# A change to a kernel

A Trainium2 kernel in raw Bass. Each change is traced through the code before it is run; then its result is given, and at the end why.

## The inputs

From the reference program:

~~~python
D_MODEL = 1024
BATCH = 1
SEQ = 2048
DEPTH = 1
DEC_BATCH = 1
DEC_SEQ = 32
PAST_LEN = 4096
CHUNK = 64
Q_BLOCK = 2 * CHUNK
HEAD_DIM = 64
D_R = D_MODEL // 2
D_F = D_MODEL - D_R
D_MIX = D_R + D_F
RWKV_HEADS = D_R // HEAD_DIM
FOX_HEADS = D_F // HEAD_DIM
DECAY_LORA = 64
A_LORA = 64
G_LORA = 128
RWKV_COLS = 3 * D_R + DECAY_LORA + A_LORA + G_LORA
FOX_COLS = 3 * D_F + FOX_HEADS + D_F
IN_COLS = RWKV_COLS + FOX_COLS
SHIFT = 2
N_EXPERTS = 32
N_GROUPS = 4
EXPERTS_PER_GROUP = N_EXPERTS // N_GROUPS
TOP_K = 2
D_EXPERT = D_MODEL // 2
MOE_BLOCK = 128
ALPHA = (2 * DEPTH) ** 0.25
BETA = (8 * DEPTH) ** -0.25
FORGET_BIAS = 3.0
LN_EPS = 1e-5
GN_EPS = 64e-5
QK_EPS = 1e-6
SCALE = HEAD_DIM ** -0.5
kernel_name = 'hybrid_rwkv7_fox_grouped_moe_stream_step'
~~~

The reference program's inputs, by name, type and shape:

~~~text
x_prompt: float32 [1, 2048, 1024]
x_sample: float32 [1, 32, 1024]
cache_fox_k: float32 [1, 1, 4096, 8, 64]
cache_fox_v: float32 [1, 1, 4096, 8, 64]
cache_fox_logf: float32 [1, 1, 4096, 8]
state_rwkv: float32 [1, 1, 8, 64, 64]
state_rwkv_shift: float32 [1, 1, 1, 1792]
w_in: float32 [1, 1024, 3848]
rwkv_mu: float32 [1, 1792]
rwkv_w0: float32 [1, 512]
rwkv_w2: float32 [1, 64, 512]
rwkv_a0: float32 [1, 512]
rwkv_a2: float32 [1, 64, 512]
rwkv_g2: float32 [1, 128, 512]
rwkv_k_k: float32 [1, 512]
rwkv_k_a: float32 [1, 512]
rwkv_r_k: float32 [1, 8, 64]
rwkv_lnx_w: float32 [1, 512]
rwkv_lnx_b: float32 [1, 512]
fox_b_f: float32 [1, 8]
fox_q_g: float32 [1, 64]
fox_k_g: float32 [1, 64]
w_out: float32 [1, 1024, 1024]
ln1_g: float32 [1, 1024]
ln1_b: float32 [1, 1024]
ln2_g: float32 [1, 1024]
ln2_b: float32 [1, 1024]
router_w: float32 [1024, 32]
router_b: float32 [32]
moe_w1: float32 [1, 32, 1024, 512]
moe_w3: float32 [1, 32, 1024, 512]
moe_w2: float32 [1, 32, 512, 1024]
~~~

## The kernel

This version passes the check below. Parts that the changes do not touch are left out, as marked.

~~~python
from contextlib import ExitStack
import concourse.bass as bass
from concourse import mybir
F32 = mybir.dt.float32
I32 = mybir.dt.int32
U32 = mybir.dt.uint32
ALU = mybir.AluOpType
ACT = mybir.ActivationFunctionType
AX_X = mybir.AxisListType.X
P = 128
D = 1024
KD = D // P
# ... lines 13 to 15 left out
NT = SEQ // P
TILES = NT + 1
ROWS = TILES * P
# ... lines 19 to 26 left out
EXPERTS = 32
# ... lines 28 to 52 left out
    def after(self, name, t):
        return self.sem, (t + self.ahead) * len(self.names) + self.names.index(name) + 1
def hold(eng, sem):
    eng.sem_inc(sem, 1)
def begin_stores(eng, stored, per_tile=16):
# ... lines 58 to 61 left out
        for slot in (0, 1):
            tile(2 * j + slot, slot, j)
    tile(NT, 0, NT // 2, **last)
def constants(nc, ctx):
# ... lines 66 to 71 left out
    ident, ones, upto, before, after = (sb(n, [P, P]) for n in ("ident", "ones", "upto", "before", "after"))
# ... lines 73 to 75 left out
    sb("expert", [P, TILES, 2])
    sb("logits", [P, TILES, EXPERTS])
    sb("gate", [P, TILES, 2])
    sb("rank", [P, TILES, 2])
    sb("counts", [P, EXPERTS])
    sb("row", [P, TILES, 2], I32)
# ... lines 82 to 95 left out
    with nc.Block() as block:
        @block.gpsimd
        def _(pool):
# ... lines 99 to 102 left out
            for out, back, op, col, row, base, fill in shapes:
                count = step(pool.memset(out[:, :], back))
                if op is not None:
# ... lines 106 to 120 left out
def fox_projection(nc, io, keep):
    with ExitStack() as ctx:
        def sb(name, shape, dt=F32):
            return ctx.enter_context(nc.sbuf_tensor(name, shape, dt))
        def sem(name):
            return ctx.enter_context(nc.semaphore(name))
        psum = [ctx.enter_context(nc.psum_tensor(f"fp{b}", [P, 512], F32)) for b in range(8)]
        X, Q, K, V, G, S, T = psum[0:2], psum[2], psum[3], psum[4], psum[5], psum[6], psum[7]
# ... lines 129 to 148 left out
        weights_loaded = sem("f_weights_loaded")
# ... lines 150 to 166 left out
        def _(sp):
# ... lines 168 to 170 left out
            with nc.allow_non_contiguous_dma(reason="small rows for all partitions"):
                sp.dma_start(bf[:, :], io["fox_b_f"].broadcast_to([P, HEADS])).then_inc(weights_loaded, 16)
                sp.dma_start(qg[:, :], io["fox_q_g"].broadcast_to([P, DH])).then_inc(weights_loaded, 16)
                sp.dma_start(kg[:, :], io["fox_k_g"].broadcast_to([P, DH])).then_inc(weights_loaded, 16)
# ... lines 175 to 300 left out
        def _(eng):
# ... lines 302 to 304 left out
            eng.wait_ge(weights_loaded, 48)
# ... lines 306 to 359 left out
C = 64
LEVELS = 6
def rwkv(nc, io, keep):
    semaphores = []
    with ExitStack() as ctx:
        def sb(name, shape, dt=F32):
            return ctx.enter_context(nc.sbuf_tensor(name, shape, dt))
# ... lines 367 to 408 left out
        weights_loaded = sem("r_weights_loaded")
# ... lines 410 to 473 left out
        def _(sp):
# ... lines 475 to 480 left out
            with nc.allow_non_contiguous_dma(reason="vectors of parameters, channels in rows"):
# ... lines 482 to 487 left out
                for dst, src in loads:
                    sp.dma_start(dst, src).then_inc(weights_loaded, 16)
# ... lines 490 to 578 left out
        def _(eng):
# ... lines 580 to 680 left out
            def prepare(u, slot, turn_no):
# ... lines 682 to 686 left out
                eng.wait_ge(weights_loaded, 16 * 11)
# ... lines 688 to 694 left out
            def turned_products(t, n):
# ... lines 696 to 701 left out
                lo = C // 2 if n == LEVELS else 0
                for e, c, p in CROSSED:
                    h = half_of(c)
                    mm = eng.matmul(CA[h, e, p * C + lo:(p + 1) * C], mab[h, e, p, :], XT[h, e, p, lo:C], start=True, stop=True)
                mm.then_inc(*pe.done(f"t{n}"))
            def products(t, n):
# ... lines 708 to 712 left out
                lo = C // 2 if n == LEVELS else 0
                for e, c, p in CROSSED:
                    h = half_of(c)
                    mm = eng.matmul(CB[h, e, p * C + lo:(p + 1) * C], X[h, e, p, :], t1[h, e, p, lo:C], start=True, stop=True)
# ... lines 717 to 867 left out
        def _(eng):
# ... lines 869 to 918 left out
            def prepare(u, s, j):
                project(u, "l")
                eng.wait_ge(weights_loaded, 16 * 11)
# ... lines 922 to 983 left out
        def _(eng):
# ... lines 985 to 994 left out
                eng.tensor_copy(earlier[h, 0, :], keep["before"][h, h])
                eng.tensor_copy(earlier[h, 1, :], keep["upto"][h, h])
                eng.tensor_copy(later[h, :], keep["after"][h, h])
            eng.memset(cum[:, :, 0:1], 0.0)
            eng.memset(st[:, :, :], 0.0)
            eng.wait_ge(weights_loaded, 16 * 11)
# ... lines 1001 to 1119 left out
            def merged(t, n):
                def each(m, lo):
                    return m.unsqueeze(1).unsqueeze(1).broadcast_to([P, 2, PAIRS, C - lo])
                lo = C // 2 if n == LEVELS else 0
                eng.wait_ge(*pe.after(f"u{n}", t))
                hold(eng, held)
                eng.copy_predicated(XT[:, :, :, lo:C], each(mask[:, 1, n - 1, lo:C], lo), eight(CB)[:, :, :, lo:C])\
# ... lines 1127 to 1236 left out
def fox_prompt(nc, io, keep):
    with ExitStack() as ctx:
        def sb(name, shape, dt=F32):
            return ctx.enter_context(nc.sbuf_tensor(name, shape, dt))
        def sem(name):
            return ctx.enter_context(nc.semaphore(name))
# ... lines 1243 to 1248 left out
        score = [[ctx.enter_context(nc.psum_tensor(f"a_score{c}{e}", [P, 512], F32)) for e in (0, 1)] for c in (0, 1)]
# ... lines 1250 to 1423 left out
        def _(eng):
            ident = keep["ident"][:, :]
            def scores(j, group):
                par = j % 2
                for t, c, m in group:
# ... lines 1429 to 1431 left out
                    for e in (0, 1):
# ... lines 1433 to 1435 left out
                        eng.matmul(score[n % 2][e][:, 0:m], pair_input(par, QUERY, t * P, P)[rows, :],
# ... lines 1437 to 1488 left out
        def _(eng):
            def exponent(j, t, e, h):
# ... lines 1491 to 1496 left out
                if prev is not None:
# ... lines 1498 to 1508 left out
        def _(eng):
            def reduce(j, group):
                par = j % 2
                for t, c, m in group:
# ... lines 1513 to 1517 left out
                    if c == 0:
                        eng.wait_ge((early_loaded if (t + 1) * P <= LATE else late_loaded)[par], 64 * (j // 2 + 1))
                        if prev is not None:
# ... lines 1521 to 1523 left out
                    for what, at, width in (("plain", 0, plain), ("diag", plain, P)):
                        if not width or (what == "diag" and not last):
                            continue
                        for e in (0, 1):
# ... lines 1528 to 1535 left out
                            eng.tensor_tensor_reduce(
                                out=cols(b, tt, e, a, width), in0=score[n % 2][e][:, at:at + width],
# ... lines 1538 to 1577 left out
def load_rows(sp, io, keep, t, slot, x_src, rows=P):
# ... lines 1579 to 1583 left out
def fox_sample(nc, io, keep):
# ... lines 1585 to 1591 left out
    with ExitStack() as ctx:
        def sb(name, shape, dt=F32):
            return ctx.enter_context(nc.sbuf_tensor(name, shape, dt))
        def sem(name):
            return ctx.enter_context(nc.semaphore(name))
        turned = [ctx.enter_context(nc.psum_tensor(f"c_turned{a}", [P, 512], F32)) for a in range(PAIRS)]
        score = [[ctx.enter_context(nc.psum_tensor(f"c_score{s}{g}", [P, 512], F32)) for g in (0, 1)] for s in (0, 1)]
# ... lines 1599 to 1615 left out
        pT, on = kT[:, 0, 0:3, :], kT[:, 1, 0, 0:P].rearrange("p (g d) -> p g d", g=2)
# ... lines 1617 to 1691 left out
        def _(eng):
# ... lines 1693 to 1704 left out
            def tails(b):
# ... lines 1706 to 1710 left out
                for g in (0, 1):
                    for n in range(BT):
                        eng.matmul(score[b % 2][g][:, n * P:(n + 1) * P], gates[:, b * BT + n, g, :], keep["after"][:, :],
                                   start=(n == 0), stop=False)
            def scores(b):
                if b == 0:
                    eng.wait_ge(queries_placed, 1)
                for a in range(PAIRS):
                    eng.wait_ge(*copied(b, a))
                    half = slice(a % 2 * DH, (a % 2 + 1) * DH)
                    mm = eng.matmul(score[b % 2][a // 2][half, :], qbd[:, a, :], kT[:, b % 2, a, :], start=False, stop=True)
                    if a % 2 == 1:
                        mm.then_inc(scored, 1)
            def new_scores():
                eng.wait_ge(reduced, 2 * (BATCHES - 1))
                eng.wait_ge(made, 6)
                for g in (0, 1):
                    out = score[BATCHES % 2][g]
# ... lines 1729 to 1735 left out
            for h in range(HEADS):
                mm = eng.matmul(score[1][0][0:CT, h:h + 1], lf[:, :, h], keep["ones"][:, 0:1], start=True, stop=True)
# ... lines 1738 to 1741 left out
            for g in (0, 1):
                mm = eng.matmul(score[1][1][:, g * CT:(g + 1) * CT],
# ... lines 1744 to 1767 left out
            def values(d):
                eng.wait_ge(p_copied, d + 1)
                for i, n in enumerate(p_copied_all[d]):
# ... lines 1771 to 1777 left out
                    for h in range(HEADS):
                        g, s = divmod(h, HG)
                        at = i * 256 + g * P + s * NEW
                        mm = eng.matmul(score[1][g][s * NEW:(s + 1) * NEW, 0:DH], pT[0:w, d % 3, at:at + NEW],
# ... lines 1782 to 1816 left out
        def _(eng):
# ... lines 1818 to 1825 left out
            eng.tensor_copy(tot[:, :, :].rearrange("n g (s i) -> n (g s) i", s=HG),
                            score[1][0][0:CT, 0:HEADS].unsqueeze(2).broadcast_to([CT, HEADS, NEW])).then_inc(tot_copied, 1)
# ... lines 1828 to 1835 left out
            eng.tensor_copy(cum[:, :, :], score[1][1][:, 0:2 * CT].rearrange("p (g n) -> p g n", g=2)).then_inc(cum_copied, 1)
            eng.wait_ge(cum_copied, 1)
            for b in range(BATCHES + 1):
                if b + 1 < BATCHES:
                    copies(b + 1)
                for g in (0, 1):
                    eng.wait_ge(scored, 2 * b + g + 1)
                    if b < BATCHES:
                        eng.tensor_tensor_reduce(
                            out=z[:, g, b * 512:(b + 1) * 512].rearrange("p (n t) -> p n t", n=BT),
                            in0=score[b % 2][g][:, :].rearrange("p (n t) -> p n t", n=BT),
                            in1=cum[:, g, b * BT:(b + 1) * BT].unsqueeze(2).broadcast_to([P, BT, P]), scale=-1.0, scalar=3.0e38,
                            op0=ALU.add, op1=ALU.min, accum_out=low[:, g, b:b + 1]).then_inc(reduced, 1)
                    else:
                        eng.tensor_tensor_reduce(
                            out=z[:, g, PAST:KEYS], in0=score[b % 2][g][:, 0:NEW], in1=zeros[:, :], scale=-1.0, scalar=3.0e38,
# ... lines 1852 to 1866 left out
            for g in (0, 1):
                eng.tensor_scalar(on[:, g, :], score[1][g][:, 0:DH], inv[:, g:g + 1], None, ALU.mult).then_inc(scaled, 1)
# ... lines 1869 to 1906 left out
    eng.indirect_dma_start(out=keep["e_x"][:, s, :], out_offset=None, in_=io["h"][:, :],
                           in_offset=bass.IndirectOffsetOnAxis(ap=index, axis=0),
                           bounds_check=ROWS - 1, oob_is_err=False).then_inc(keep["e_x_loaded"][s], 16)
def mix(nc, io, keep):
    with ExitStack() as ctx:
        def sb(name, shape, dt=F32):
            return ctx.enter_context(nc.sbuf_tensor(name, shape, dt))
        def sem(name):
            return ctx.enter_context(nc.semaphore(name))
        FT = ctx.enter_context(nc.psum_tensor("m_FT", [P, 512], F32))
        M = [[ctx.enter_context(nc.psum_tensor(f"m_M{s}{b}", [P, 512], F32)) for b in range(2)] for s in range(2)]
        HT = [ctx.enter_context(nc.psum_tensor(f"m_HT{b}", [P, 512], F32)) for b in range(2)]
        SC = ctx.enter_context(nc.psum_tensor("m_SC", [P, 512], F32))
        w = keep["shared"]
        rw = sb("m_rw", [P, KD, EXPERTS])
        gain, offset = sb("m_gain", [P, D]), sb("m_offset", [P, D])
# ... lines 1923 to 1929 left out
        ROUTED = [(0, 5), (5, 10), (10, 14), (14, NT), (NT, TILES)]
        LAST = len(ROUTED) - 1
        rb = sb("t_rb", [P, EXPERTS])
        score, sel, selm, gm, both, rank, base = (sb("t_" + n, [P, TILES, EXPERTS]) for n in (
            "score", "sel", "selm", "gm", "both", "rank", "base"))
        top = sb("t_top", [P, TILES, GROUPS, 8])
        gs, gbest, ebest = (sb("t_" + n, [P, TILES, 8]) for n in ("gs", "gbest", "ebest"))
        gidx, eidx = sb("t_gidx", [P, TILES, 8], U32), sb("t_eidx", [P, TILES, 8], U32)
        gid, gsum, ginv = (sb("t_" + n, [P, TILES]) for n in ("gid", "gsum", "ginv"))
        pick = sb("t_pick", [P, TILES, 2, EXPERTS])
        prod = sb("t_prod", [P, TILES, 2, EXPERTS])
        graw = sb("t_graw", [P, TILES, 2])
        COUNTS = [(SC, 2 * EXPERTS, 8 * EXPERTS)] * 3 + [(M[1][0], 0, 8 * EXPERTS), (M[1][1], 0, 8 * EXPERTS)]
        N2 = 2 * TILES
# ... lines 1944 to 1959 left out
        weights_loaded = sem("m_weights_loaded")
# ... lines 1961 to 1965 left out
        steps, chosen, based, picked, counted = (sem("t_" + n) for n in ("steps", "chosen", "based", "picked", "counted"))
        numbered, ends_known, blocks_turned = sem("d_numbered"), sem("d_ends_known"), sem("d_blocks_turned")
        blocks_known, marked, placed = sem("d_blocks_known"), sem("d_marked"), sem("d_placed")
        sums_copied, frames_summed, frames_known = sem("d_sums_copied"), sem("d_frames_summed"), sem("d_frames_known")
        fpe = Steps(sem("m_turned_pe_steps"), ["fT"])
        mpe = Steps(sem("m_product_pe_steps"), ["m"])
        mact = Steps(sem("m_product_act_steps"), ["fT"])
        mdve = Steps(sem("m_product_dve_steps"), ["f"])
        pe = Steps(sem("m_pe_steps"), ["hT0", "hT1", "score"])
        sact = Steps(sem("m_std_act_steps"), ["std"])
        act = Steps(sem("m_act_steps"), ["hT0", "hT1", "score"])
        dve = Steps(sem("m_dve_steps"), ["z0", "z1", "stats", "mv", "eps", "rstd", "norm", "gain", "out"])
        block = ctx.enter_context(nc.Block())
        @block.sync
        def _(sp):
            begin_stores(sp, stored)
            def store(t):
                sp.wait_ge(*dve.after("out", t))
                sp.dma_start(io["h"][t * P:(t + 1) * P, :], h[:, t % 2, :]).then_inc(stored[t % 2], 16)
            with nc.allow_non_contiguous_dma(reason="small rows for all partitions"):
                sp.dma_start(rw[:, :, :], io["router_w"].rearrange("(c p) n -> p c n", p=P)).then_inc(weights_loaded, 16)
                sp.dma_start(gain[:, :], io["ln1_g"].broadcast_to([P, D])).then_inc(weights_loaded, 16)
                sp.dma_start(offset[:, :], io["ln1_b"].broadcast_to([P, D])).then_inc(weights_loaded, 16)
                sp.dma_start(rb[:, :], io["router_b"].unsqueeze(0).broadcast_to([P, EXPERTS])).then_inc(bias_loaded, 16)
            for t in range(2, TILES):
                sp.wait_ge(*dve.after("z1", t - 2))
                if t < NT:
                    load_rows(sp, io, keep, t, t % 2, io["x_prompt"][0, t * P:(t + 1) * P, :])
                else:
                    sp.wait_ge(rows_padded, 1)
                    load_rows(sp, io, keep, t, t % 2, io["x_sample"][0], NEW)
                store(t - 2)
            store(NT - 1)
            store(NT)
            first_row, second_row = expert_loads(sp, io, keep)
            sp.wait_ge(blocks_known, 1)
            hold(sp, keep["e_sp_held"])
            first_row(0, 0, "w1")
            second_row(0, "w1")
            first_row(0, 0, "w3")
            second_row(0, "w3")
            sp.wait_ge(stored[0], 16 * (NT // 2 + 2))
            sp.wait_ge(stored[1], 16 * (NT // 2 + 1))
        @block.gpsimd
        def _(eng):
            eng.memset(keep["fy"][NEW:2 * NEW, NT, :], 0.0).then_inc(rest_zeroed, 1)
            eng.memset(keep["fy"][DH:P, NT, :], 0.0).then_inc(rest_zeroed, 1)
            eng.wait_ge(rest_zeroed, 2)
            eng.memset(gs[:, :, :], FAR).then_inc(padded, 1)
            eng.wait_ge(padded, 1)
            eng.iota(count_i[:, :], pattern=[[1, P]], base=0, channel_multiplier=0).then_inc(numbered, 1)
            eng.wait_ge(numbered, 1)
            eng.iota(frame_i[:, :], pattern=[[P, TILES], [0, 2]], base=0, channel_multiplier=1).then_inc(numbered, 1)
            eng.wait_ge(numbered, 2)
            eng.iota(col_i[:, :], pattern=[[-1, 2]], base=0, channel_multiplier=1).then_inc(numbered, 1)
            eng.wait_ge(numbered, 3)
            eng.tensor_copy(count[:, :], count_i[:, :]).then_inc(numbered, 1)
            eng.wait_ge(numbered, 4)
            eng.tensor_copy(frame[:, :], frame_i[:, :]).then_inc(numbered, 1)
            eng.wait_ge(numbered, 5)
            eng.tensor_copy(col[:, :], col_i[:, :]).then_inc(numbered, 1)
            eng.wait_ge(numbered, 6)
            eng.memset(frame[NEW:2 * NEW, 2 * NT:N2], 0.0).then_inc(numbered, 1)
            eng.wait_ge(numbered, 7)
            eng.memset(frame[DH:P, 2 * NT:N2], 0.0).then_inc(numbered, 1)
            eng.wait_ge(numbered, 8)
            eng.wait_ge(*dve.after("z1", NT - 2))
            eng.memset(x[0], 0.0).then_inc(rows_padded, 1)
            eng.wait_ge(stored[0], 16 * (NT // 2 + 2))
            eng.wait_ge(stored[1], 16 * (NT // 2 + 1))
            eng.wait_ge(frames_known, 1)
            for s in (0, 1):
                gather_frames(eng, io, keep, s, keep["frame_of"][:, s:s + 1])
        @block.tensor
        def _(eng):
            fpe.begin(eng)
            mpe.begin(eng)
            pe.begin(eng)
            ident = keep["ident"][:, :]
            def turn_f(t):
                eng.wait_ge(*mdve.after("f", t))
                eng.wait_ge(*mact.after("fT", t - 1))
# ... lines 2048 to 2054 stand in the diff
                for c in range(PAIRS):
# ... lines 2056 to 2061 stand in the diff
                        mm = eng.matmul(M[slot][half][:, :], fT[:, c, :],
                                        w[1][:, c, half * 512:(half + 1) * 512], start=False, stop=(c == PAIRS - 1))
                mm.then_inc(*mpe.done("m"))
            def turn_h(t):
                eng.wait_ge(*dve.after("out", t))
                for half in (0, 1):
                    eng.wait_ge(*act.after(f"hT{half}", t - 1))
                    for k in range(4):
                        c = 4 * half + k
                        mm = eng.transpose(HT[half][:, k * P:(k + 1) * P], h[:, t % 2, c * P:(c + 1) * P], ident)
                    mm.then_inc(*pe.done(f"hT{half}"))
            def scores(t):
# ... lines 2074 to 2080 stand in the diff
                mm.then_inc(*pe.done("score"))
            def ranks(n):
                lo, hi = ROUTED[n]
# ... lines 2084 to 2090 stand in the diff
                eng.matmul(bank[:, at_total:at_total + m], keep["ones"][0:rows, :], rhs, start=True, stop=True)
# ... lines 2092 to 2112 stand in the diff
            eng.matmul(info_row[0:1, 0:P], be[:, 0:1], ident, start=True, stop=True)
            eng.matmul(info_row[0:1, P:2 * P], fresh[:, :], ident, start=True, stop=True)
            eng.matmul(info_row[0:1, 2 * P:3 * P], fresh[:, :], keep["upto"][:, :], start=True, stop=True)\
               .then_inc(blocks_turned, 1)
            for n, (a, b) in enumerate(PIECES):
                eng.wait_ge(marked, n + 1)
                for m in range(a, b):
                    on = slice(m % 2 * HALF_ROWS, (m % 2 + 1) * HALF_ROWS)
                    mm = eng.matmul(frames[on, 0:HALF_BLOCKS], in_row[:, m, :], in_block[:, m, :],
                                    start=(m < 2), stop=(m >= N2 - 2))
            mm.then_inc(placed, 1)
            eng.wait_ge(sums_copied, 1)
            eng.matmul(frames_back[0:HALF_ROWS, 0:BLOCKS], stack[:, :], sums[:, 0:BLOCKS], start=True, stop=True)
            eng.matmul(frames_back[HALF_ROWS:P, 0:BLOCKS], stack[:, :], sums[:, BLOCKS:HALF_BLOCKS], start=True, stop=True)\
               .then_inc(frames_summed, 1)
        @block.scalar
        def _(eng):
            mact.begin(eng)
            sact.begin(eng)
            act.begin(eng)
            def copy_f(t):
                eng.wait_ge(*fpe.after("fT", t))
                eng.wait_ge(*mpe.after("m", t - 1))
                eng.copy(fT[:, :, :], FT[:, :].rearrange("p (a t) -> p a t", a=PAIRS)).then_inc(*mact.done("fT"))
            def deviation(t):
                eng.wait_ge(*dve.after("eps", t))
                eng.activation(std[:, :], mv[:, 2:3], ACT.Sqrt).then_inc(*sact.done("std"))
            def copy_h(t):
                for half in (0, 1):
                    eng.wait_ge(*pe.after(f"hT{half}", t))
                    eng.wait_ge(*pe.after("score", t - 1))
                    eng.copy(hT[:, 4 * half:4 * half + 4, :], HT[half][:, :].rearrange("p (a t) -> p a t", a=4))\
                       .then_inc(*act.done(f"hT{half}"))
            def copy_score(t):
                eng.wait_ge(*pe.after("score", t))
                eng.copy(keep["logits"][:, t, :], SC[:, 0:EXPERTS]).then_inc(*act.done("score"))
                for lo, hi in ROUTED:
                    if t == hi - 1:
                        eng.wait_ge(*act.after("score", t))
# ... lines 2152 to 2165 stand in the diff
            mdve.begin(eng)
            dve.begin(eng)
            eng.wait_ge(rest_zeroed, 2)
            count_of = [0]
            def at(ins):
                count_of[0] += 1
                ins.then_inc(steps, 1)
                eng.wait_ge(steps, count_of[0])
            def gate_f(t):
                eng.wait_ge(loaded[t % 2], 48 * (t // 2 + 1))
                eng.wait_ge(*fpe.after("fT", t - 1))
                eng.tensor_tensor(f[:, :].unsqueeze(1), keep["fy"][:, t:t + 1, :], og[t % 2].unsqueeze(1),
                                  ALU.mult).then_inc(*mdve.done("f"))
            def tile(t):
                slot = t % 2
                eng.wait_ge(*mpe.after("m", t))
                eng.wait_ge(*dve.after("out", t - 1))
                for half in (0, 1):
                    c = slice(half * 512, (half + 1) * 512)
                    eng.scalar_tensor_tensor(out=z[:, c], in0=x[slot][:, c], scalar=ALPHA, in1=M[slot][half][:, :],
                                             op0=ALU.mult, op1=ALU.add).then_inc(*dve.done(f"z{half}"))
                eng.wait_ge(*dve.after("z1", t))
                eng.wait_ge(stored[slot], 16 * (t // 2 + 1))
                eng.wait_ge(*pe.after("hT1", t - 1))
                normalise(eng, dve, held, sact.after("std", t), z[:, :], stats, mv, std[:, :], t)
                eng.wait_ge(*dve.after("norm", t))
                eng.tensor_tensor(z[:, :], z[:, :], gain[:, :], ALU.mult).then_inc(*dve.done("gain"))
                eng.wait_ge(*dve.after("gain", t))
                eng.tensor_tensor(h[:, slot, :], z[:, :], offset[:, :], ALU.add).then_inc(*dve.done("out"))
            def prepare():
                eng.wait_ge(bias_loaded, 16)
                eng.wait_ge(padded, 1)
                eng.wait_ge(numbered, 8)
                at(eng.tensor_tensor(stack[:, :], keep["ident"][:, 0:HALF_ROWS], keep["ident"][:, HALF_ROWS:P], ALU.add))
                at(eng.memset(clear[:, 0:1], 0.0))
                at(eng.tensor_tensor(clear[:, 1:2], keep["ident"][:, 0:1], keep["ident"][:, BLOCKS:BLOCKS + 1], ALU.add))
                at(eng.tensor_scalar(clear[:, 1:2], clear[:, 1:2], 2.0 * EXPERTS, None, ALU.mult))
                eng.memset(base[:, 0, :], 0.0).then_inc(based, 1)
            def choose(n):
                lo, hi = ROUTED[n]
                g, m = slice(lo, hi), hi - lo
                def over(ap, rest):
                    return ap.unsqueeze(2).broadcast_to([P, m, rest])
                def row(ap):
                    return ap.unsqueeze(1).broadcast_to([P, m, EXPERTS])
                def maxima(done, values, best, index):
                    for t in range(lo, hi):
                        eng.max(out=best[:, t, :], in_=values[:, t, :]).then_inc(chosen, 1)
                    eng.wait_ge(chosen, done + m)
                    for t in range(lo, hi):
                        eng.max_index(out=index[:, t, :], in_max=best[:, t, :], in_values=values[:, t, :])\
                           .then_inc(chosen, 1)
                    eng.wait_ge(chosen, done + 2 * m)
                eng.wait_ge(scored, n + 1)
                at(eng.tensor_tensor(sel[:, g, :], score[:, g, :], row(rb[:, :]), ALU.add))
                for t in range(lo, hi):
                    for k in range(GROUPS):
                        ins = eng.max(out=top[:, t, k, :], in_=sel[:, t, k * PER_GROUP:(k + 1) * PER_GROUP])
                    ins.then_inc(chosen, 1)
                eng.wait_ge(chosen, 5 * lo + m)
                at(eng.tensor_tensor(gs[:, g, 0:GROUPS].unsqueeze(3), top[:, g, :, 0:1], top[:, g, :, 1:2], ALU.add))
                maxima(5 * lo + m, gs, gbest, gidx)
                at(eng.tensor_copy(gid[:, g], gidx[:, g, 0:1].rearrange("p t o -> p (t o)")))
                at(eng.tensor_tensor(gm[:, g, :], row(keep["group_of"][:, :]), over(gid[:, g], EXPERTS), ALU.is_equal))
                at(eng.tensor_scalar(selm[:, g, :], gm[:, g, :], -FAR, FAR, ALU.mult, ALU.add))
                at(eng.tensor_tensor(gm[:, g, :], gm[:, g, :], sel[:, g, :], ALU.mult))
                at(eng.tensor_tensor(selm[:, g, :], selm[:, g, :], gm[:, g, :], ALU.add))
                maxima(5 * lo + 3 * m, selm, ebest, eidx)
                at(eng.tensor_copy(keep["expert"][:, g, :], eidx[:, g, 0:2]))
                for i in (0, 1):
                    at(eng.tensor_tensor(pick[:, g, i, :], row(keep["expert_id"][:, :]),
                                         keep["expert"][:, g, i:i + 1].broadcast_to([P, m, EXPERTS]), ALU.is_equal))
                eng.tensor_tensor(both[:, g, :], pick[:, g, 0, :], pick[:, g, 1, :], ALU.add).then_inc(picked, 1)
            def gates(lo, hi):
                g = slice(lo, hi)
                for i in (0, 1):
                    at(eng.tensor_tensor(prod[:, g, i, :], pick[:, g, i, :], score[:, g, :], ALU.mult))
                at(eng.tensor_reduce(graw[:, g, :], prod[:, g, :, :], AX_X, ALU.add))
                at(eng.tensor_tensor(gsum[:, g].unsqueeze(2), graw[:, g, 0:1], graw[:, g, 1:2], ALU.add))
                at(eng.reciprocal(ginv[:, g], gsum[:, g]))
                at(eng.tensor_tensor(keep["gate"][:, g, :], graw[:, g, :],
                                     ginv[:, g].unsqueeze(2).broadcast_to([P, hi - lo, 2]), ALU.mult))
            def bases(n):
                lo, hi = ROUTED[n]
# ... lines 2250 to 2256 stand in the diff
                    following = base[:, t + 1, :] if t < NT else keep["counts"][:, :]
                    eng.tensor_tensor(following, base[:, t, :], total, ALU.add).then_inc(based, 1)
                if n < LAST:
                    earlier(n)
            def earlier(n):
                lo, hi = ROUTED[n]
                bank, at_before, at_total = COUNTS[n]
                eng.wait_ge(based, hi + 1)
                eng.tensor_tensor(rank[:, lo:hi, :].rearrange("p t e -> p (t e)"),
                                  bank[:, at_before:at_before + (hi - lo) * EXPERTS],
                                  base[:, lo:hi, :].rearrange("p t e -> p (t e)"), ALU.add).then_inc(counted, 1)
            def places(lo, hi):
                g, c = slice(lo, hi), slice(2 * lo, 2 * hi)
                k = 2 * (hi - lo)
                for i in (0, 1):
                    at(eng.tensor_tensor(prod[:, g, i, :], pick[:, g, i, :], rank[:, g, :], ALU.mult))
                at(eng.tensor_reduce(keep["rank"][:, g, :], prod[:, g, :, :], AX_X, ALU.add))
                at(eng.tensor_copy(rank_i[:, c], keep["rank"][:, g, :].rearrange("p n i -> p (n i)")))
                at(eng.tensor_scalar(part_i[:, 0, c], rank_i[:, c], 6, None, ALU.arith_shift_right))
                at(eng.tensor_scalar(part_i[:, 1, c], rank_i[:, c], HALF_ROWS - 1, None, ALU.bitwise_and))
                at(eng.tensor_copy(part[:, :, c], part_i[:, :, c]))
                at(eng.tensor_tensor(in_row[:, c, :], count[:, 0:HALF_ROWS].unsqueeze(1).broadcast_to([P, k, HALF_ROWS]),
                                     part[:, 1, c].unsqueeze(2).broadcast_to([P, k, HALF_ROWS]), ALU.is_equal))
                at(eng.tensor_tensor(in_row[:, c, :], in_row[:, c, :],
                                     frame[:, c].unsqueeze(2).broadcast_to([P, k, HALF_ROWS]), ALU.mult))
            def behind(t):
# ... lines 2283 to 2293 stand in the diff
            gate_f(0)
            gate_f(1)
            for t in range(TILES):
                tile(t)
                if t + 2 < TILES:
# ... lines 2299 to 2305 stand in the diff
            choose(LAST)
            bases(LAST - 1)
            bases(LAST)
            eng.wait_ge(based, TILES + 1)
            at(eng.tensor_scalar(ci[:, :], keep["counts"][:, :], float(HALF_ROWS - 1), None, ALU.add))
            at(eng.tensor_scalar(ci[:, :], ci[:, :], 6, None, ALU.arith_shift_right))
            at(eng.tensor_copy(nb[:, :], ci[:, :]))
            at(eng.tensor_tensor_scan(out=end[:, :], data0=keep["ones"][:, 0:EXPERTS], data1=nb[:, :], initial=0.0,
                                      op0=ALU.mult, op1=ALU.add))
            at(eng.tensor_tensor(cmp[:, :, :], end[:, :].unsqueeze(1).broadcast_to([P, 2, EXPERTS]),
                                 col[:, :].unsqueeze(2).broadcast_to([P, 2, EXPERTS]), ALU.is_le))
            at(eng.tensor_reduce(be[:, :], cmp[:, :, :], AX_X, ALU.add))
            at(eng.scalar_tensor_tensor(out=be[:, :], in0=be[:, :], scalar=float(EXPERTS - 1), in1=clear[:, :],
                                        op0=ALU.min, op1=ALU.add))
            eng.tensor_tensor(fresh[:, :], be[:, 0:1], be[:, 1:2], ALU.not_equal).then_inc(ends_known, 1)
            at(eng.tensor_tensor(first[:, :], end[:, :], nb[:, :], ALU.subtract))
            at(eng.tensor_tensor(eq[:, :, :], pick[:, :, :, :].rearrange("p t i e -> p (t i) e"),
                                 first[:, :].unsqueeze(1).broadcast_to([P, N2, EXPERTS]), ALU.mult))
            eng.wait_ge(blocks_turned, 1)
            at(eng.tensor_copy(keep["block_info"][:, :, :],
                               info_row[0:1, 0:3 * P].rearrange("o (i b) -> o i b", i=3)[:, :, 0:HALF_BLOCKS]))
            eng.tensor_scalar(keep["block_info"][:, 2, :], keep["block_info"][:, 2, :], 1, None, ALU.bitwise_and)\
               .then_inc(blocks_known, 1)
            at(eng.tensor_reduce(half_block[:, :], eq[:, :, :], AX_X, ALU.add))
            eng.wait_ge(counted, LAST)
            earlier(LAST)
            eng.wait_ge(counted, LAST + 1)
            places(ROUTED[LAST - 1][0], TILES)
            at(eng.tensor_tensor(half_block[:, :], half_block[:, :], part[:, 0, :], ALU.add))
            for a, b in PIECES:
                eng.tensor_tensor(in_block[:, a:b, :], count[:, 0:HALF_BLOCKS].unsqueeze(1).broadcast_to([P, b - a, HALF_BLOCKS]),
                                  half_block[:, a:b].unsqueeze(2).broadcast_to([P, b - a, HALF_BLOCKS]), ALU.is_equal)\
                   .then_inc(marked, 1)
            eng.wait_ge(placed, 1)
            eng.tensor_copy(sums[:, :], frames[:, 0:HALF_BLOCKS]).then_inc(sums_copied, 1)
            eng.wait_ge(frames_summed, 1)
            eng.tensor_copy(keep["frame_of"][:, :], frames_back[:, 0:BLOCKS]).then_inc(frames_known, 1)
            at(eng.tensor_scalar(second[:, :], half_block[:, :], float(BLOCKS), None, ALU.is_ge))
            at(eng.scalar_tensor_tensor(out=half_block[:, :], in0=half_block[:, :], scalar=float(P), in1=part[:, 1, :],
                                        op0=ALU.mult, op1=ALU.add))
            at(eng.scalar_tensor_tensor(out=keep["row"][:, :, :].rearrange("p n i -> p (n i)"), in0=second[:, :],
                                        scalar=float(HALF_ROWS - BLOCKS * P), in1=half_block[:, :],
                                        op0=ALU.mult, op1=ALU.add))
            gates(ROUTED[LAST - 1][0], TILES)
def experts(nc, io, keep):
    with ExitStack() as ctx:
        def sb(name, shape, dt=F32):
            return ctx.enter_context(nc.sbuf_tensor(name, shape, dt))
        def sem(name):
            return ctx.enter_context(nc.semaphore(name))
        KE = DE // P
        XT = [ctx.enter_context(nc.psum_tensor(f"e_XT{b}", [P, 512], F32)) for b in range(2)]
        H1 = ctx.enter_context(nc.psum_tensor("e_H1", [P, 512], F32))
        H3 = ctx.enter_context(nc.psum_tensor("e_H3", [P, 512], F32))
        GT = ctx.enter_context(nc.psum_tensor("e_GT", [P, 512], F32))
        Y = [ctx.enter_context(nc.psum_tensor(f"e_Y{b}", [P, 512], F32)) for b in range(2)]
        w2 = sb("e_w2", [P, 3, KE, D])
        first_of, second_of = keep["e_first"], keep["e_second"]
        first_of["w2"], second_of["w2"] = w2[:, 0:2, :, :], w2[:, 2, :, :]
        upper, lower = slice(0, HALF_ROWS), slice(HALF_ROWS, P)
        idx = sb("e_idx", [P, 2], I32)
        x = keep["e_x"]
        xT = sb("e_xT", [P, 2, KD, P])
        a = sb("e_a", [P, DE])
        g = sb("e_g", [P, DE])
        gT = sb("e_gT", [P, KE, P])
        y = sb("e_y", [P, 2, D])
        first_loaded, second_loaded = keep["e_first_loaded"], keep["e_second_loaded"]
        pool = Steps(sem("e_pool_steps"), ["idx"])
        x_loaded = keep["e_x_loaded"]
        stored = [sem(f"e_stored{s}") for s in (0, 1)]
        held, sp_held = sem("e_pool_held"), keep["e_sp_held"]
        xpe = Steps(sem("e_x_pe_steps"), ["xT0", "xT1"], ahead=2)
        xact = Steps(sem("e_x_act_steps"), ["xT0"])
        xdve = Steps(sem("e_x_dve_steps"), ["xT1"])
        pe = Steps(sem("e_pe_steps"), ["h1", "h3"])
        act = Steps(sem("e_act_steps"), ["a"])
        dve = Steps(sem("e_dve_steps"), ["g"])
        ype = Steps(sem("e_y_pe_steps"), ["gT", "y0", "y1"])
        yact = Steps(sem("e_y_act_steps"), ["y0"])
# ... lines 2386 to 2438 left out
        def _(eng):
# ... lines 2440 to 2455 left out
            def product(name, b, s, j, place):
                w, out = {"h1": "w1", "h3": "w3"}[name], {"h1": H1, "h3": H3}[name]
                for k in range(KD):
                    on, off = k == 0, k == KD - 1
                    eng.matmul(out[lower, :], xT[:, s, k, lower], second_of[w][:, k, :], start=on, stop=off)
                    mm = eng.matmul(out[upper, :], xT[:, s, k, upper], first_of[w][:, bass.ds(place, 1), k, :], start=on, stop=off)
                mm.then_inc(*pe.done(name))
# ... lines 2463 to 2479 left out
            def body(b, s, j, first=False, following=True):
# ... lines 2481 to 2485 left out
                product("h1", b, s, j, place)
# ... lines 2487 to 2490 left out
                product("h3", b, s, j, place)
# ... lines 2492 to 2561 left out
def combine(nc, io, keep):
    with ExitStack() as ctx:
        def sb(name, shape, dt=F32):
            return ctx.enter_context(nc.sbuf_tensor(name, shape, dt))
        def sem(name):
            return ctx.enter_context(nc.semaphore(name))
# ... lines 2568 to 2576 left out
        weights_loaded = sem("z_weights_loaded")
# ... lines 2578 to 2592 left out
        def _(sp):
# ... lines 2594 to 2606 left out
            sp.dma_start(gain[:, :], io["ln2_g"].broadcast_to([P, D])).then_inc(weights_loaded, 16)
            sp.dma_start(offset[:, :], io["ln2_b"].broadcast_to([P, D])).then_inc(weights_loaded, 16)
            load(2)
            load(3)
            for t in range(TILES):
                if t + SLOTS < TILES:
                    load(t + SLOTS)
                store(t)
            for s in range(SLOTS):
                sp.wait_ge(stored[s], 16 * len(range(s, TILES, SLOTS)))
        @block.gpsimd
        def _(eng):
# ... lines 2619 to 2630 left out
            eng.wait_ge(weights_loaded, 32)
            for t in range(TILES):
                s, _ = turn(t)
                if t + SLOTS < TILES:
# ... lines 2635 to 2638 left out
        def _(eng):
            pe.begin(eng)
            eng.wait_ge(scaled_made, 1)
            for t in range(TILES):
# ... lines 2643 to 2656 left out
        def _(eng):
# ... lines 2658 to 2675 left out
            for t in range(TILES):
                s, _ = turn(t)
                if t + 2 < TILES:
# ... lines 2679 to 2683 left out
        def _(eng):
# ... lines 2685 to 2687 left out
            eng.wait_ge(weights_loaded, 32)
# ... lines 2689 to 2696 left out
            for t in range(TILES):
# ... lines 2698 to 2711 left out
def build(nc, io):
    with ExitStack() as ctx:
        keep = constants(nc, ctx)
        io["xT"] = nc.dram_tensor("scratch_xT", (TILES, P, D), F32, kind="Internal").ap()
# ... lines 2716 to 2720 left out
        with ExitStack() as inner:
# ... lines 2722 to 2727 left out
            keep["fy"] = inner.enter_context(nc.sbuf_tensor("fy", [P, TILES, DG], F32))
# ... lines 2729 to 2734 left out
            keep["e_first"] = {"w1": keep["fy"][:, 0:NT, :].rearrange("p (s k) n -> p s k n", s=2),
                               "w3": inner.enter_context(nc.sbuf_tensor("e_w3", [P, 2, KD, DE], F32))[:, :, :, :]}
# ... lines 2737 to 2779 left out
~~~

## The check

Each version is built for the chip and then run in the instruction-level simulator with its race detector on. The run must end, and the outputs must be finite and agree with the reference within bounds. A version can fail by a data race, a semaphore race, a deadlock, NaN or inf, wrong values, a read of memory that it has not written, or a refusal by the build. The simulator fills memory that was never written with NaN and refuses most reads of bytes that still belong to an earlier tile. The race detector takes semaphore waits and drains, with what follows from them, as order. Queue order serves between TensorE's matmuls and transposes, except in the row-tile case below; on another engine it does not order a compute instruction's write after an earlier compute instruction's read, whatever the distance. It also counts as data races, when nothing orders them, two engines on one PSUM bank and 32-partition quadrant, reads included; two matmuls from different row tiles of one tiling mode into one bank and quadrant; and two Pool instructions in which different Q7 cores both read or both write the same 16 partitions, the cores being counted from each operand's start partition. A wait on an engine's compute instruction covers its earlier compute instructions. Most reads of SBUF or PSUM bytes last written under another tensor's name are refused, padding included.

## Change 1, to the kernel above

~~~diff
--- before.py
+++ after.py
@@ -2048,7 +2048,7 @@
                 for a in range(PAIRS):
                     mm = eng.transpose(FT[:, a * P:(a + 1) * P], f[:, a * P:(a + 1) * P], ident)
                 mm.then_inc(*fpe.done("fT"))
-            def product(t):
+            def product_of_ry(t):
                 slot = t % 2
                 if t >= 2:
                     eng.wait_ge(*dve.after("z1", t - 2))
@@ -2056,6 +2056,8 @@
                     for half in (0, 1):
                         eng.matmul(M[slot][half][:, :], ry[slot][:, c, :], w[0][:, c, half * 512:(half + 1) * 512],
                                    start=(c == 0), stop=False)
+            def product_of_f(t):
+                slot = t % 2
                 eng.wait_ge(*mact.after("fT", t))
                 for c in range(PAIRS):
                     for half in (0, 1):
@@ -2074,7 +2076,7 @@
                 eng.wait_ge(*act.after("hT1", t))
                 eng.wait_ge(*act.after("score", t - 1))
                 for n, (lo, hi) in enumerate(ROUTED):
-                    if COUNTS[n][0] is SC and t == min(hi + 2, NT):
+                    if COUNTS[n][0] is SC and t == hi + 1:
                         eng.wait_ge(counted, n + 1)
                 for c in range(KD):
                     mm = eng.matmul(SC[:, 0:EXPERTS], hT[:, c, :], rw[:, c, :], start=(c == 0), stop=(c == KD - 1))
@@ -2084,7 +2086,7 @@
                 bank, at_before, at_total = COUNTS[n]
                 eng.wait_ge(picked, n + 1)
                 if bank is SC:
-                    eng.wait_ge(*act.after("score", hi + 1))
+                    eng.wait_ge(*act.after("score", hi))
                 m = (hi - lo) * EXPERTS
                 rows = NEW if lo == NT else P
                 rhs = both[0:rows, lo:hi, :].rearrange("p t e -> p (t e)")
@@ -2092,21 +2094,22 @@
                 eng.matmul(bank[:, at_before:at_before + m], keep["before"][0:rows, :], rhs, start=True, stop=True)\
                    .then_inc(ranked, 1)
             eng.wait_ge(keep["w_out_loaded"], 32)
-            turn_f(0)
-            product(0)
+            for t in (0, 1):
+                turn_f(t)
+                product_of_ry(t)
+                product_of_f(t)
             eng.wait_ge(weights_loaded, 48)
-            turn_f(1)
-            product(1)
             for t in range(TILES):
                 turn_h(t)
                 if t + 2 < TILES:
                     turn_f(t + 2)
+                    product_of_ry(t + 2)
                 scores(t)
                 for n, (lo, hi) in enumerate(ROUTED):
-                    if COUNTS[n][0] is SC and t == hi + 1:
+                    if COUNTS[n][0] is SC and t == hi:
                         ranks(n)
                 if t + 2 < TILES:
-                    product(t + 2)
+                    product_of_f(t + 2)
             ranks(LAST - 1)
             ranks(LAST)
             eng.wait_ge(ends_known, 1)
@@ -2152,14 +2155,13 @@
                         eng.activation(score[:, lo:hi, :], keep["logits"][:, lo:hi, :], ACT.Sigmoid).then_inc(scored, 1)
             copy_f(0)
             copy_f(1)
+            deviation(0)
             for t in range(TILES):
-                if t < NT:
-                    deviation(t)
                 copy_h(t)
                 if t + 2 < TILES:
                     copy_f(t + 2)
-                if t == NT - 1:
-                    deviation(NT)
+                if t + 1 < TILES:
+                    deviation(t + 1)
                 copy_score(t)
         @block.vector
         def _(eng):
@@ -2250,7 +2252,7 @@
                 bank, at_before, at_total = COUNTS[n]
                 eng.wait_ge(ranked, n + 1)
                 if bank is SC:
-                    eng.wait_ge(*act.after("score", min(hi + 1, NT)))
+                    eng.wait_ge(*act.after("score", hi))
                 for t in range(lo, hi):
                     eng.wait_ge(based, t + 1)
                     total = bank[:, at_total + (t - lo) * EXPERTS:at_total + (t - lo + 1) * EXPERTS]
@@ -2283,11 +2285,11 @@
                 if t == 0:
                     prepare()
                 for n, (lo, hi) in enumerate(ROUTED[:LAST - 1]):
-                    if t == hi + 2 and t < NT:
-                        eng.wait_ge(counted, n)
+                    if t == hi + 1:
                         bases(n)
-                        eng.wait_ge(counted, n + 1)
-                        places(lo, hi)
+                        if n < LAST - 2:
+                            eng.wait_ge(counted, n + 1)
+                            places(lo, hi)
                     if t == hi:
                         choose(n)
                         gates(lo, hi)
@@ -2299,7 +2301,6 @@
                     gate_f(t + 2)
                 if t < NT:
                     behind(t)
-            bases(LAST - 2)
             choose(LAST - 1)
             eng.wait_ge(counted, LAST - 1)
             places(*ROUTED[LAST - 2])
~~~

### Trace

1. Hunks in order.
- `product` splits into `product_of_ry` and `product_of_f` (banks M[slot][0..1], `ry`, `fT`).
- `scores` waits `counted` at `t == hi + 1` instead of `min(hi + 2, NT)`.
- `ranks` waits for score copy `hi` instead of `hi + 1`.
- The PE prologue runs tiles 0 and 1 completely, and `eng.wait_ge(weights_loaded, 48)` now follows both. In the loop, `ry` products come before `scores`, `ranks` runs at `t == hi`, and `f` products come last.
- ACT: `deviation(0)` goes ahead of the loop, `deviation(t + 1)` before `copy_score(t)`.
- `bases` waits for score copy `hi`.
- `behind` runs `bases(n)` at `hi + 1`, with `places` only for n < 2; `bases(LAST - 2)` after the loop is gone.

2. Split product: can the M group be damaged while open? `product_of_ry(t + 2)` starts M[slot] with `start=(c == 0)` and ends `stop=False`. Until `product_of_f(t + 2)`, only `scores` and, at t = 5, 10, 14, `ranks(0..2)` run, all in SC. The Trainium skill (PSUM) limits the clearing by a first matmul to its own bank, so the partial sum in M survives. M[slot] reuse keeps `dve.after("z1", t - 2)`. `ry` for t follows `turn_f(t)`, whose `f` comes from `gate_f(t)` after `loaded[t % 2]`. These hold.

3. `fT` and FT. `copy_f(t + 2)` waits `mpe.after("m", t + 1)`, issued at the end of PE trip t - 1; `product_of_f(t + 2)` waits for that copy. `turn_f(t + 2)` waits for copy t + 1. No overwrite is left unordered.

4. SC: does `ranks(0)` meet a reader? At t = 5 PE issues `scores(5)`, then waits `picked` 1 and score copy 5, so ACT has left SC. DVE reads in `bases(0)` at t = 6 after `ranked` 1 and score copy 5. PE's next SC write, `scores(6)`, waits `counted` 1, which `earlier(0)` raises after its last read; copy 6 waits for `scores(6)`. The same holds at 10/11 and 14/15. Columns 64..223 and 256..415 fit in 512. The bank is handed over properly.

5. Deadlock, middle trip hi = 5. `ranks(0)` needs `choose(0)` in `behind(5)`, which needs score copy 4. ACT reaches that copy after `deviation(5)`, which needs eps of `tile(5)`; that tile needs m of 5, finished in PE trip 3. Score copy 5 follows `deviation(6)`, from `tile(6)`, needing m of 6 (trip 4) and `hT1` of 5, which PE issued before `ranks(0)`. `gate_f(7)` on DVE precedes `behind(5)`, so `turn_f(7)` is fed. No circle.

6. Deadlock, last trips. `behind(14)` does `choose(2)`; `ranks(2)` at t = 14 waits score copy 14, behind `deviation(15)`, from `tile(15)`, whose m of 15 came in trip 13. `behind(15)` does `bases(2)`, raising `counted` to 3 and `based` to 15. `scores(15)` waits `counted` 3. `tile(16)` follows `behind(15)`, needs m of 16 from trip 14, and feeds `deviation(16)` ahead of score copy 15. After the loop `choose(3)`, `counted` 3 and `places(10, 14)` proceed. The removed `bases(LAST - 2)` is replaced by the call at t = 15. This terminates.

7. The moved wait: who depended on `weights_loaded` besides `scores`? The semaphore counts three DMAs: `rw`, `gain`, `offset`. DVE reads two of them: `eng.tensor_tensor(z[:, :], z[:, :], gain[:, :], ALU.mult)` and the addition of `offset`. The printed vector block has no wait on `weights_loaded`, so order must come through another engine.
Before the change: PE issued `turn_f(1)` after the wait; `copy_f(1)` on ACT waits `fpe.after("fT", 1)`; `deviation(0)` followed `copy_f(1)`; DVE's normalisation of tile 0 waits `sact.after("std", 0)`. So `gain` in `tile(0)` came after the weights by that chain.

8. After the change the chain for tile 0: PE waits `w_out_loaded`, then `turn_f(0)`, products 0, `turn_f(1)`, products 1, and only then `weights_loaded`. `copy_f(1)` needs `turn_f(1)` and m of 0, both now ahead of the wait. `deviation(0)` therefore proves nothing about the three DMAs.
Could another wait in `tile(0)` supply it? `mpe.after("m", 0)` is met before the wait. `dve.after("out", -1)` and `pe.after("hT1", -1)` are preset by `begin`. `stored[0]` at 16 comes from `begin_stores`, ahead of the loads. `loaded[0]` at 48 counts the rows of tile 0. `rest_zeroed` is Pool's. `bias_loaded` is waited in `prepare`, after `tile(0)`.
The body of `normalise` is left out, but its printed arguments contain neither `gain` nor `weights_loaded`.
Issue on SP gives no completion order either: the Trainium skill (DMA) makes the full semaphore count the sign that data has landed. So the tile 0 reads of `gain` and `offset` are unordered with the DMAs that write them.

9. Extent. Tile 1 waits `pe.after("hT1", 0)`, and `turn_h(0)` is issued after the PE wait, so tile 1 onward is ordered. `rw` is first read in `scores(0)`, also after it. Only tile 0 is exposed.

10. Weighing. The missing order is certain on every schedule, since no printed wait joins the loads of `gain` and `offset` to DVE before `tile(0)`. If the loads happened to be late, the reads could also meet unwritten or foreign bytes, but that depends on timing. The forecast is a data race on `gain`, then `offset`, between SP's DMA and VectorE in the first tile.

Verdict before the run: it fails with a data race (chance of passing: 5 in 100).

### Result

The version failed with a data race.

~~~text
RaceCondition: Single-core race (core 0)
READ(m_gain) without proper synchronization with prior op WRITE(m_gain) that updates m_weights_loaded to 32, but this READ only waited on m_weights_loaded >= 0. The prior op is SDMA packets on HWDGE queue of SP (qSPDynamicHW) engines 0,1,2,3,4,5,6,7,8,9,10,11,12,13,14,15 (#286 on engine 0).
Prior Instruction I-23744 :  SP DMACopy out=[dt.float32@m_gain_set:[[1024, 128], [1, 1024]]] in=[dt.float32@in_ln1_g_set:[[0, 128], [1, 1024]]] queue=qSPDynamicHW mode=Copy oob_is_err=True cce_op=AluOpType.bypass single_packet=False ant_dge_precooked=True  update:S[m_weights_loaded]+=16
Current Instruction I-25130 : DVE TensorTensor wait:S[m_dve_steps]>=16 out=[dt.float32@m_z_set:[[1024, 128], [1, 1024]]] in=[dt.float32@m_z_set:[[1024, 128], [1, 1024]], dt.float32@m_gain_set:[[1024, 128], [1, 1024]]] op=AluOpType.mult  update:S[m_dve_steps]++1
~~~

## Trying a fix

Steps 7 and 8 found this: `m_gain` is written by I-23744, whose increment takes `m_weights_loaded` to 32, and read by I-25130 having waited for 0. VectorE needs its own wait for 48, covering `offset` too; placing it after `gate_f(1)` keeps PE's new order.

~~~diff
--- before.py
+++ after.py
@@ -2296,4 +2296,5 @@
             gate_f(0)
             gate_f(1)
+            eng.wait_ge(weights_loaded, 48)
             for t in range(TILES):
                 tile(t)
~~~

All three loads count 16 each, so 48 orders `gain` and `offset` before `tile(0)` and every later tile. SP issues these loads before its first wait on `z1`, and both `f` tiles are already handed to PE, so no circle is likely; `begin_stores` is left out. A second fault in the moved SC handover could still show, but steps 4 to 6 recount correctly. Chance of passing: 88 in 100.

The patched version passed the check.

The run confirms that the fault is gone and that no second one shows in the check; the patched version was not run on a chip. The patch cures the fault and undoes no part of the change. As the wait stands before `tile(0)`, both `z` halves and the normalisation of tile 0 can no longer overlap the three loads. No run tested the change's other hunks alone.

## Why change 1 failed

A wait for the full count, made by the reader or by work that it waits for, orders a load before its reader. The Trainium skill (DMA) rules that only the full semaphore count shows that data has landed. Before the change `turn_f(1)` stood behind PE's wait and so protected tile 0. A chip could therefore multiply by stale SBUF bytes if the load ran late; not run.

The trace in hindsight. Steps 7 and 8 decided it, and they hold. The message's wait for `m_dve_steps` 16 is the wait for `norm` of tile 0 if `ahead`, whose default is left out, is 1. That places the reported read in tile 0; that no later tile is exposed rests on step 9's chain and not on the message. The `offset` race is not in the message, which stops at `gain`; it follows from the same missing order. Steps 4 to 6 dealt with the SC handover and the deadlock doubts; the patched version keeps that order and passed, which supports them in the simulator only. What `begin_stores`, `begin`, `loaded` and `normalise` do rested on left-out lines, the last named as such in step 8.

To carry over. When a wait on loads moves later in one engine's queue, or work moves ahead of it, list every reader of every buffer that its semaphore counts, on other engines too, and check whether each is still ordered after the loads, by its own wait or through other work, or leaned on work that no longer stands behind that wait.
